# A change to a kernel

A Trainium2 kernel in Tile. Each change is traced through the code before it is run; then its result is given, and at the end why.

## The inputs

From the reference program:

~~~python
D_MODEL = 1024
BATCH = 1
SEQ = 1024
DEPTH = 2
PLE_DIM = 256
N_EVEN = (DEPTH + 1) // 2
N_ODD = DEPTH // 2
A_WIDTH = D_MODEL // 2
A_GROUPS = 4
A_GROUP_DIM = A_WIDTH // A_GROUPS
A_CHUNK = 128
B_HEADS = 4
B_HEAD_DIM = (D_MODEL // 2) // B_HEADS
B_WIDTH = B_HEADS * B_HEAD_DIM
B_CONV = 4
B_CHUNK = 64
C_HEADS = 8
C_HEAD_DIM = D_MODEL // (2 * C_HEADS)
C_VALUE_DIM = 2 * C_HEAD_DIM
Q_BLOCK = 128
D_FF = 4 * D_MODEL
EVEN_IN = 2 * A_WIDTH + 4 * B_WIDTH + 2 * B_HEADS
NORM_EPS = 1e-6
RES_SCALE = 0.5
kernel_name = 'hybrid_gmlp_gdn_diffattn_trunk'
_drawn_inputs = setup_inputs
def setup_inputs(seed: int = 0) -> dict:
    key = jax.random.key(seed)
    ks = jax.random.split(key, 32)
    f32 = jnp.float32
    def normal(k, shape, scale):
        return jax.random.normal(k, shape, f32) * scale
    def gain(k, shape):
        return 1.0 + 0.1 * jax.random.normal(k, shape, f32)
    dt = jnp.exp(jax.random.uniform(ks[9], (N_EVEN, B_HEADS), f32,
                                    minval=math.log(1e-3), maxval=math.log(1e-1)))
    return {
        'x': normal(ks[0], (BATCH, SEQ, D_MODEL), 1.0),
        'p': normal(ks[1], (DEPTH, BATCH, SEQ, PLE_DIM), 1.0),
        'ln_mix_e': gain(ks[2], (N_EVEN, D_MODEL)),
        'w_in_e': normal(ks[3], (N_EVEN, D_MODEL, EVEN_IN), D_MODEL ** -0.5),
        'gmlp_v_gain': gain(ks[4], (N_EVEN, A_WIDTH)),
        'gmlp_ws': normal(ks[5], (N_EVEN, A_GROUPS, A_CHUNK, A_CHUNK), A_CHUNK ** -0.5),
        'gmlp_bs': gain(ks[6], (N_EVEN, A_GROUPS, A_CHUNK)),
        'gdn_conv': normal(ks[7], (N_EVEN, B_CONV, 3 * B_WIDTH), B_CONV ** -0.5),
        'gdn_a_log': jnp.log(jax.random.uniform(ks[8], (N_EVEN, B_HEADS), f32, minval=1.0, maxval=16.0)),
        'gdn_dt_bias': dt + jnp.log(-jnp.expm1(-dt)),
        'gdn_out_gain': gain(ks[10], (N_EVEN, B_HEAD_DIM)),
        'w_out_e': normal(ks[11], (N_EVEN, A_WIDTH + B_WIDTH, D_MODEL), (A_WIDTH + B_WIDTH) ** -0.5 * RES_SCALE),
        'ln_mix_o': gain(ks[12], (N_ODD, D_MODEL)),
        'w_qkv_o': normal(ks[13], (N_ODD, D_MODEL, 3 * C_HEADS * C_VALUE_DIM), D_MODEL ** -0.5),
        'attn_q_gain': gain(ks[14], (N_ODD, C_HEAD_DIM)),
        'attn_k_gain': gain(ks[15], (N_ODD, C_HEAD_DIM)),
        'diff_lambda': normal(ks[16], (N_ODD, 4, C_HEAD_DIM), 0.1),
        'attn_sub_gain': gain(ks[17], (N_ODD, C_VALUE_DIM)),
        'w_out_o': normal(ks[18], (N_ODD, C_HEADS * C_VALUE_DIM, D_MODEL), (C_HEADS * C_VALUE_DIM) ** -0.5 * RES_SCALE),
        'ln_mlp': gain(ks[19], (DEPTH, D_MODEL)),
        'w_mlp1': normal(ks[20], (DEPTH, D_MODEL, D_FF), D_MODEL ** -0.5),
        'w_mlp2': normal(ks[21], (DEPTH, D_FF, D_MODEL), D_FF ** -0.5 * RES_SCALE),
        'ln_ple': gain(ks[22], (DEPTH, D_MODEL)),
        'w_ple_gate': normal(ks[23], (DEPTH, D_MODEL, D_MODEL), D_MODEL ** -0.5),
        'w_ple_proj': normal(ks[24], (DEPTH, PLE_DIM, D_MODEL), PLE_DIM ** -0.5 * RES_SCALE),
    }
def setup_inputs(seed=0):
    import zlib
    import numpy as np
    out = dict(_drawn_inputs(seed))
    spreads = {}
    factors = {'gmlp_v_gain': 3.496,
     'attn_q_gain': 3.067,
     'attn_k_gain': 3.262,
     'ln_ple': 5.002,
     'diff_lambda': 3.143}
    for name, (base, spread) in spreads.items():
        noise = np.random.default_rng([zlib.crc32(name.encode()), seed]).standard_normal(out[name].shape)
        drawn = base * np.exp(spread * noise) if base else spread * noise
        out[name] = __import__('jax').numpy.asarray(drawn.astype(out[name].dtype))
    for name, factor in factors.items():
        out[name] = (out[name] * factor).astype(out[name].dtype)
    return out
~~~

## The kernel

This version passes the check below. Parts that the changes do not touch are left out, as marked.

~~~python
import functools
import itertools
import math
from contextlib import ExitStack
import concourse.bass as bass
import concourse.tile as tile
from concourse import mybir
from concourse.masks import make_identity
F32 = mybir.dt.float32
F32R = mybir.dt.float32r
AF = mybir.ActivationFunctionType
ALU = mybir.AluOpType
AX = mybir.AxisListType
PSUM = bass.MemoryType.PSUM
DRAM = bass.MemoryType.DRAM
P = 128
D = 1024
S = 1024
KT = D // P
NT = S // P
HT = 512
EPS = 1e-6
TB = 4
RB = 8
AHEAD = 7
WB = 12
EARLY = 3000
LAG = 3
# ... lines 29 to 36 stand in the diff
    def __init__(self, tc):
        self.tc, self.engine = tc, tc.nc.tensor
        self.fill = False
        self.start(0)
    def start(self, lag):
        self.lag, self.last, self.before = lag, None, [None] * lag
        self.floor = None
    def slot(self):
        self.before.append(self.last)
    def behind(self, inst, mark):
        self.tc.add_manual_dep(inst.ins, mark, mybir.DependencyInfo(mybir.DependencyClass.NoSync, mybir.DependencyReason.DATA), reason="order of issue")
    def _next(self, inst):
# ... lines 49 to 53 left out
        if not self.fill:
# ... lines 55 to 57 left out
    def matmul(self, *a, **k):
        self._next(self.engine.matmul(*a, **k))
    def transpose(self, *a, **k):
        self._next(self.engine.transpose(*a, **k))
class Weight:
# ... lines 63 to 72 left out
    def load(self):
        ks = slice(len(self.raws) * self.per, min(self.nk, (len(self.raws) + 1) * self.per))
# ... lines 75 to 78 left out
    def at(self, k, cols=slice(None)):
        return [x[:, k % self.per, cols] for x in self.tiles[k // self.per]]
class Proj:
    def __init__(self, label, srcs, m, units, n, lo_engine=None):
        self.label, self.srcs, self.m, self.units, self.n, self.lo_engine = label, srcs, m, units, n, lo_engine
class Trunk:
    def __init__(self, tc, ctx):
        self.tc, self.nc = tc, tc.nc
        nc = self.nc
        self.cp = ctx.enter_context(tc.tile_pool(name="const", bufs=1))
        self.wp = ctx.enter_context(tc.tile_pool(name="w", bufs=2))
        self.hp = ctx.enter_context(tc.tile_pool(name="hs", bufs=1))
        self.tp = ctx.enter_context(tc.tile_pool(name="tmp", bufs=TB))
        self.sp = ctx.enter_context(tc.tile_pool(name="small", bufs=2))
        self.rp = ctx.enter_context(tc.tile_pool(name="region", bufs=1))
        self.ps = ctx.enter_context(tc.tile_pool(name="ps", bufs=2, space=PSUM))
        self.wide = ("mm",)
        self.dp = ctx.enter_context(tc.tile_pool(name="dram", bufs=1, space=DRAM))
        self.n = self.turn = 0
        self.pe = Ordered(tc)
        self.ident = self.cp.tile([P, P], F32, name="ident")
        make_identity(nc, self.ident)
        self.identr = self.cp.tile([P, P], F32R, name="identr")
        nc.vector.tensor_copy(self.identr, self.ident)
# ... lines 103 to 112 left out
    def tmp(self, cols=HT):
        t = self.tp.tile([P, HT], F32, tag="t", name=self.nm("t"))
        return t if cols == HT else t[:, :cols]
    def slot(self, tag, shape, dt=F32, name="s"):
        return self.rp.tile(shape, dt, tag=tag, name=self.nm(name))
    def aux(self, shape, tag, name):
        return self.ps.tile(shape, F32, tag=tag, name=self.nm(name))
    def mm_ps(self):
        self.turn += 1
        return self.aux([P, HT], self.wide[self.turn % len(self.wide)], "mm")
# ... lines 123 to 133 left out
    def stream(self, projs, first=None):
        def load(j):
            if j < len(projs):
                return Weight(self, projs[j].srcs, KT, projs[j].m, projs[j].lo_engine)
        nxt, later = first or load(0), []
        nxt.split()
        for j, cur in enumerate(projs):
            w, nxt = nxt, load(j + 1)
            for u, after in enumerate(cur.units(w)):
                for f in later:
                    f()
                later = [after] if after else []
                if nxt:
                    nxt.split(min(4, u * 4 // cur.n + 1))
                elif u >= cur.n - 1:
                    while later:
                        later.pop()()
                yield
    def mm3(self, ps, a, b, first, last, more=False):
        mm = functools.partial(self.pe.matmul, skip_group_check=more)
        mm(ps, lhsT=a[0], rhs=b[0], start=first, stop=False)
        mm(ps, lhsT=a[0], rhs=b[1], start=False, stop=False)
        mm(ps, lhsT=a[1], rhs=b[0], start=False, stop=last)
    def new_hs(self):
        self.hs_new = [[None] * KT, [None] * KT]
# ... lines 159 to 162 left out
    def split(self, src, hi, lo, lo_engine=None):
        self.nc.scalar.copy(hi, src)
        (lo_engine or self.nc.vector).tensor_tensor(lo, src, f32(hi), ALU.subtract)
        return hi, lo
    def put_h(self, k, half, h, gain):
        nc = self.nc
        hi, lo = self.hs_parts(half, k)
        nc.scalar.activation(hi, h, AF.Copy, scale=gain)
        nc.vector.scalar_tensor_tensor(lo, h, gain, f32(hi), ALU.mult, ALU.subtract)
        self.hs_new[half][k] = (hi, lo)
    def add_square(self, half, h):
# ... lines 174 to 177 left out
        else:
            sq = self.tmp()
# ... lines 180 to 184 left out
    def rms(self, half, sqs, ms=None, rows=True):
# ... lines 186 to 195 left out
        if rows:
            pb = self.aux_ps()
            for t in range(4):
                self.pe.matmul(pb[:, t * P : (t + 1) * P], lhsT=r[:, t : t + 1].to_broadcast([P, P]), rhs=self.ident, start=True, stop=True)
# ... lines 200 to 202 left out
    def mlp(self, x, x_tags, gain, w1, w2, gain_next, h_dram, p):
# ... lines 204 to 213 left out
        def operands():
            t3 = []
            for k in range(4):
                for m in (k, 4 + k):
                    self.normed(x[1][m], m, 1, gain)
                tt(x12[k], x22[k], x12[k], ALU.subtract)
                t3.append(self.split(x12[k], *self.hs_parts(1, k)))
            t2 = large(("A4", "A5"))
            for k in range(4):
                tt(x11[k], x12[k], x11[k], ALU.add)
                self.split(x11[k], *t2[k])
            t1s = []
            def make_t4():
                for k in range(4):
                    tt(x21[k], x21[k], x11[k], ALU.subtract)
                t4 = [self.split(x21[k], *t) for k, t in enumerate(large((x_tags[1][0], x_tags[0][0])))]
                t1s.extend(tt(self.tmp(), x22[k], x11[k], ALU.subtract) for k in range(4))
# ... lines 231 to 234 left out
            return t3, t2, make_t4, make_t1
# ... lines 236 to 239 left out
        def block(c, r, k):
            out = []
            for i in range(2):
                out.append(self.raw(2, 256))
                r0, c0 = (4 * k + 2 * i) * P, c * 512 + r * 256
                nc.sync.dma_start(out[i], w1[r0 : r0 + 2 * P, c0 : c0 + 256].rearrange("(k p) m -> p k m", p=P))
            return out
        def product(raws, b, ps=None):
# ... lines 248 to 336 left out
        t3, t2, make_t4, make_t1 = operands()
# ... lines 338 to 346 left out
        acc = [[accs[2 * h + m // 4][:, m % 4] for h in range(2)] for m in range(KT)]
# ... lines 348 to 381 left out
        def product2(n, ps=None, beside={}):
# ... lines 383 to 405 left out
        ps = product2(1, beside={8: (1, 0)})
# ... lines 407 to 409 left out
        ps = product2(6)
        for q in range(4):
            tt(u[q], u[q], ps[q], ALU.add)
        ps = product2(5, beside={4: (0, 4), 8: (0, 0), 12: (1, 4)})
# ... lines 414 to 422 left out
        ps = product2(7)
# ... lines 424 to 431 left out
        ps = product2(2)
# ... lines 433 to 461 left out
    def ple(self, pT, acc, wg, wpj, gain_next, h_dram):
        nc = self.nc
        gates = []
        def close():
# ... lines 466 to 472 left out
            t2 = self.tmp()
# ... lines 474 to 542 left out
    def load_x(self, rows, half, gain, h_dram):
# ... lines 544 to 546 left out
        def keep(k, ps):
            xt = self.slot(f"c{k % 4}", [P, HT], F32, "xt")
# ... lines 549 to 599 left out
    def attention(self, w_qkv, w_out, gain_next, h_dram):
# ... lines 601 to 615 left out
        def proj(label, srcs, t2s, evac):
            def units(w):
                for t2 in t2s:
                    ps = self.mm_ps()
                    for i in range(2):
                        h, c = tok(2 * t2 + i)
                        for k in range(KT):
                            self.mm3(ps[:, 256 * i : 256 * (i + 1)], [x[:, c] for x in hs[h][k]], w.at(k), k == 0, k == KT - 1)
                            if k == 3 or (k == 7 and i == 0):
                                yield None
                    yield evac(t2, ps)
            n = 256 // len(srcs)
            return Proj(label, [(ap, i * n) for i, ap in enumerate(srcs)], 256, units, 4 * len(t2s), nc.gpsimd)
        def proj_qk(hd, qk):
            def evac(t2, ps):
# ... lines 631 to 640 left out
                def scale():
# ... lines 642 to 692 left out
        class Block:
# ... lines 694 to 726 left out
            def transpose(me):
                me.aT = []
                for c in range((me.n + HT - 1) // HT):
                    k0, k1 = 4 * c, min(me.b + 1, 4 * c + 4)
                    pt = self.aux([P, HT], "tr", "tr")
                    for k in range(k0, k1):
                        self.pe.transpose(pt[:, (k - k0) * P : (k - k0 + 1) * P], me.lg[0][:, k * P : (k + 1) * P], self.ident)
                    me.aT.append(self.slot(next(aT_tag), [P, HT], F32, "aT"))
                    nc.scalar.copy(me.aT[c][:, : (k1 - k0) * P], pt[:, : (k1 - k0) * P])
            def value(me):
# ... lines 737 to 749 left out
                bs = slice(4 * hf, 4 * hf + 4)
                c0 = self.sp.tile([P, 4], F32, tag="c0", name=self.nm("c0"))
# ... lines 752 to 789 left out
        fill = self.stream(projs)
# ... lines 791 to 847 left out
    def mix_part(self, h, n, w_out, h_dram):
        nc = self.nc
        cols = slice(h * HT, (h + 1) * HT)
        for m in range(KT):
            if m % 2 == 0:
                w = self.weight(w_out[0 : n * P, m * P : (m + 2) * P], n, 256)
            res = self.tmp()
            nc.sync.dma_start(res, h_dram[m, :, cols])
            ps = self.mm_ps()
            for k in range(n):
                self.mm3(ps, w.at(k, slice((m % 2) * P, (m % 2 + 1) * P)), self.mixed[h][k], k == 0, k == n - 1)
# ... lines 859 to 861 left out
            nc.sync.dma_start(h_dram[m, :, cols], res)
    def mix_out(self, h, acc, w_out, h_dram, gain_next, k0=0):
        nc = self.nc
        cols = slice(h * HT, (h + 1) * HT)
        n = KT - k0
        wide = 256 if n == KT else 512
        for m in range(KT):
            ml = m % (wide // P)
            if ml == 0:
                w = self.weight(w_out[k0 * P :, m * P : m * P + wide], n, wide, per=512 // wide)
            a = acc(m)
            nc.sync.dma_start(a, h_dram[m, :, cols])
            ps = self.mm_ps()
            for k in range(n):
                if h == 1 and k0 and (m, k) == (6, 0):
                    self.pe.floor = self.rb_mark
                self.mm3(ps, w.at(k, slice(ml * P, (ml + 1) * P)), self.mixed[h][k0 + k], k == 0, k == n - 1)
                self.pe.floor = None
                if k < n - 1:
                    yield
            nc.vector.tensor_tensor(a, a, ps, ALU.add)
            self.add_square(h, a)
            nc.sync.dma_start(h_dram[m, :, cols], a)
            yield
        self.sqs_last = self.sqs[h]
        if h == 0:
            self.rb[0] = self.rms(0, self.sqs[0])[1]
            self.rb_mark = self.pe.mark
            lows = []
            for m in range(KT):
                a = acc(m)
                inst = nc.vector.scalar_tensor_tensor(a, a, gain_next[:, m : m + 1], self.rb[0], ALU.mult, ALU.mult)
                if m > 1:
                    self.pe.behind(inst, lows[m - 2])
                hi, lo = self.hs_new[0][m] = self.hs_parts(0, m)
                nc.scalar.copy(hi, a)
                lows.append(nc.vector.tensor_tensor(lo, a, f32(hi), ALU.subtract).ins.name)
        yield
# ... lines 900 to 902 left out
    def even_mix(self, first, rows_of_rest, rest_of_x, w_in, ws, bs, conv, a_log, dt_bias, v_gain, o_gain, masks, w_out, gain_next, h_dram):
        nc = self.nc
        NC = NT
        G = 4
        HD = 128
# ... lines 908 to 911 left out
        def carve(shape, i=1):
# ... lines 913 to 915 left out
            assert used[i] <= 512
# ... lines 917 to 924 left out
        self.mixed = [[None] * KT, [None] * KT]
        def rt(t):
            return r[t // 4][:, t % 4 : t % 4 + 1]
        aux = self.aux
        def flat(ap):
            return ap.rearrange("p a b -> p (a b)")
# ... lines 931 to 934 left out
        z_dram = self.dp.tile([NC, P, 512], F32, name="z_dram")
        small = {n: carve([P, NC, G]) for n in ("hb", "beta", "g", "nbe")}
        ba = carve([P, NC, 8])
        eg = carve([P, 3, NC, G])
        ec, dec, etot = eg[:, 0], eg[:, 1], eg[:, 2]
# ... lines 940 to 944 left out
        og = carve([P, HD])
        wT = self.slot("c9", [P, G, P], F32, "wT")
        tails = carve([P, 12, 3])
        state = self.slot("c7", [P, G, HD], F32, "state")
        nc.vector.memset(state, 0.0)
        def gates():
            nc.scalar.activation(nea, nea, AF.Exp)
            nc.scalar.activation(hb, ba[:, :, 0:4], AF.Tanh, scale=0.5)
            nc.vector.tensor_scalar(beta, hb, 0.5, 0.5, ALU.mult, ALU.add)
            nc.vector.tensor_scalar(hb, beta, 0.5, None, ALU.mult)
            y, e = small["nbe"], g
# ... lines 956 to 962 left out
            for i, ms in enumerate(((U,), (V,), (U, V))):
                for m in ms:
                    self.pe.matmul(pg[:, i], lhsT=m, rhs=flat(g), start=m is ms[0], stop=m is ms[-1])
            nc.scalar.activation(eg.rearrange("p a c h -> p a (c h)"), pg, AF.Exp)
            nc.vector.tensor_copy(flat(gsum), pg[:, 0])
            self.split(flat(gsum), flat(gparts[:, 0]), flat(gparts[:, 1]))
            nc.vector.tensor_scalar(flat(nsum), pg[:, 0], -1.0, None, ALU.mult)
        def spatial_weights():
            wsr = self.tmp().rearrange("p (g t) -> p g t", g=G)
            nc.sync.dma_start(wsr, ws.rearrange("g t s -> t g s"))
            pt = aux([P, G, P], "aux", "pws")
            for i in range(G):
                self.pe.transpose(pt[:, i], wsr[:, i], self.ident)
            nc.vector.tensor_tensor(wT, pt, bc(U, G, 1), ALU.mult)
        qkv_lo, z_lo, uv_lo = nc.vector, nc.vector, nc.vector
        qkv, made = {}, set()
        def proj_qkv(i, j, hfs):
            def units(w):
                for hf in hfs:
                    if (i, hf) not in qkv:
                        qkv[i, hf] = self.slot(f"A{i + 3 * hf}", [P, G, HT], F32, "qkv")
                    first = (i, hf, j) == (1, 0, 0)
                    pss = [self.mm_ps() for _ in range(2)] if first else []
                    for k, ml in itertools.product(range(KT), range(2)) if first else ():
                        self.mm3(pss[ml], w.at(k, slice(ml * P, (ml + 1) * P)), hs_first[k], k == 0, k == KT - 1)
                        if k < KT - 1:
                            yield None
                    for ml in range(2):
                        m = i * 4 + j * 2 + ml
                        ps = pss[ml] if first else self.mm_ps()
                        for k in range(0 if first else KT):
                            self.mm3(ps, w.at(k, slice(ml * P, (ml + 1) * P)), hs[hf][k], k == 0, k == KT - 1)
                            if k < KT - 1:
                                yield None
                        cx = self.slot(f"c{10 + m % 2}", [P, 3 + HT], F32, "cx")
                        if hf:
                            nc.vector.tensor_copy(cx[:, 0:3], tails[:, m])
                        else:
                            nc.vector.memset(cx[:, 0:3], 0.0)
                        nc.vector.tensor_tensor(cx[:, 3:], ps, rb[hf], ALU.mult)
                        if not hf:
                            nc.vector.tensor_copy(tails[:, m], cx[:, HT : HT + 3])
                        y = self.tmp()
                        nc.scalar.activation(y, cx[:, 3:], AF.Copy, scale=conv[:, 3, m : m + 1])
                        for tap in range(3):
                            nc.vector.scalar_tensor_tensor(y, cx[:, tap : tap + HT], conv[:, tap, m : m + 1], y, ALU.mult, ALU.add)
                        th = self.tmp()
                        nc.scalar.activation(th, y, AF.Tanh, scale=0.5)
                        nc.vector.scalar_tensor_tensor(qkv[i, hf][:, m % 4], th, 1.0, y, ALU.add, ALU.mult)
                        made.add((i, hf, m % 4))
                        yield None
            c0 = 1024 + i * 512 + j * 256
            return Proj("qkv", [(w_in[:, c0 : c0 + 256], 0)], 256, units, 16 * len(hfs), qkv_lo)
        def proj_tok(label, w, t2, done):
            wide = w.m > 256
            ps = [] if wide else [self.mm_ps()]
            for i in range(2):
                t = 2 * t2 + i
                c = slice((t % 4) * P, (t % 4 + 1) * P)
                if wide:
                    ps.append(self.mm_ps())
                o = ps[i][:, 0:264] if wide else ps[0][:, 256 * i : 256 * (i + 1)]
                for k in range(KT):
                    self.mm3(o, [x[:, c] for x in hs[t // 4][k]], w.at(k), k == 0, k == KT - 1)
                    if k % 2 and (k < 7 or i == 0):
                        yield None
            yield done(ps if wide else [ps[0][:, 0:256], ps[0][:, 256:512]])
        def proj_z(j):
            def units(w):
                for t2 in range(4):
                    def done(ps):
                        z = self.tmp() if j else self.slot(f"c{2 + t2 % 2}", [P, HT], F32, "z")
                        for i in range(2):
                            if j == 0:
                                nc.vector.tensor_scalar(ba[:, 2 * t2 + i], ps[i][:, 256:264], rt(2 * t2 + i), None, ALU.mult)
                            nc.scalar.activation(z[:, i * 256 : (i + 1) * 256], ps[i][:, 0:256], AF.Copy, scale=rt(2 * t2 + i))
                        th = self.tmp() if j else self.slot(f"c{4 + t2 % 2}", [P, HT], F32, "z")
                        nc.scalar.activation(th, z, AF.Tanh, scale=0.5)
                        nc.vector.scalar_tensor_tensor(z, th, 1.0, z, ALU.add, ALU.mult)
# ... lines 1042 to 1076 stand in the diff
                    t = 2 * t2 + i
                    x = gv[:, t].rearrange("p (g d) -> p g d", d=HD)
                    nc.vector.tensor_reduce(mean[:, i], x, AX.X, ALU.add)
                    nc.vector.tensor_scalar(mean[:, i], mean[:, i], 1.0 / HD, None, ALU.mult)
                    nc.gpsimd.tensor_tensor(x, x, bc(mean[:, i], HD), ALU.subtract)
                    sq = self.tmp()
                    nc.scalar.activation(sq, gv[:, t], AF.Square)
                    nc.vector.tensor_reduce(var[:, i], sq.rearrange("p (g d) -> p g d", d=HD), AX.X, ALU.add)
                nc.vector.tensor_scalar(var, var, 1.0 / HD, EPS, ALU.mult, ALU.add)
                rv = self.sp.tile([P, 8], F32, tag="lrv", name=self.nm("rv"))
                nc.gpsimd.tensor_tensor(rv, flat(var), self.mhalf[:, 0:8], ALU.pow)
                for i in range(2):
# ... lines 1089 to 1112 stand in the diff
            nc.scalar.copy(hi, flat(pt))
            nc.vector.tensor_tensor(lo, flat(pt), f32(hi), ALU.subtract)
            self.mixed[hf][k] = (hi, lo)
        def put_b(hf):
            assert len(closed) >= 4 * (hf + 1)
            for i in range(G):
                pt = self.mm_ps().rearrange("p (t i) -> p t i", i=P)
                for t in range(4):
                    self.pe.transpose(pt[:, t], qkv[0, hf][:, i, t * P : (t + 1) * P], self.ident)
                put_ab(hf, 4 + i, pt)
                yield
        spill = self.dp.tile([NC, 3, P, G * P], F32, name="spill")
        diag = self.dp.tile([NC, G, 4, 32, 32], F32, name="diag")
        solved = self.dp.tile([P, 1024], F32, name="solved")
        nbe = small["nbe"]
        def part(i, c):
            hf = c // 4
            assert all((i, hf, m) in made for m in range(G))
            return qkv[i, hf][:, :, slice((c % 4) * P, (c % 4 + 1) * P)]
# ... lines 1132 to 1139 left out
        def keep(c, i, t):
            nc.sync.dma_start(spill[c, i], flat(t))
        def fetch(c, i, t):
            nc.sync.dma_start(flat(t), spill[c, i])
            return t
        def ahead(c):
# ... lines 1146 to 1150 left out
            for own, other in ((gsum, 1), (nsum, -1)):
                e = self.slot(("c6", "d0")[c % 2] if other > 0 else f"c{2 + c % 2}", [P, G, P], F32, "dec")
                for h in range(G):
                    nc.scalar.activation(e[:, h], pd[:, h], AF.Exp, scale=-float(other), bias=own[:, c, h : h + 1])
                nc.gpsimd.affine_select(e, e, pattern=[[0, G], [-other, P]], base=0, channel_multiplier=other, compare_op=ALU.is_gt if other > 0 else ALU.is_ge, fill=0.0)
                out.append(e)
            am, du = out
            keep(c, 1, du)
            k = part(1, c)
            pt = aux([P, G, P], "tr", "pk")
            for h in range(G):
                self.pe.transpose(pt[:, h], k[:, h], self.ident)
            rk = inverse_length(pt, "rk", self.slot(f"c{4 + c % 2}", [P, G, HD], F32, "sq"))
            kt = self.slot(f"c{c % 2}", [P, G, HD], F32, "kt")
            for h in range(G):
# ... lines 1166 to 1174 stand in the diff
            for h in range(G):
                self.pe.matmul(pp[:, h], lhsT=k[:, h], rhs=k[:, h], start=True, stop=True)
            for h in range(G):
                nc.vector.scalar_tensor_tensor(am[:, h], pp[:, h], sc[:, h : h + 1], am[:, h], ALU.mult, ALU.mult)
            for b in range(4):
                z = slice(32 * b, 32 * b + 32)
                nc.sync.dma_start(diag[c, :, b].rearrange("h i j -> i h j"), am[z, :, z])
            keep(c, 0, am)
            yield
# ... lines 1184 to 1198 stand in the diff
        mid, ch = {}, {}
        def prep(c):
            k, v = part(1, c), part(2, c)
            kt = fetch(c, 2, self.slot(f"c{c % 2}", [P, G, HD], F32, "kt"))
            du = fetch(c, 1, self.slot(f"c{2 + c % 2}", [P, G, P], F32, "dec"))
            pt = aux([P, G, P], "tr", "pv")
            for h in range(G):
                self.pe.transpose(pt[:, h], v[:, h], self.ident)
            vb = v
            for h in range(G):
                nc.scalar.activation(vb[:, h], pt[:, h], AF.Copy, scale=hb[:, c, h : h + 1])
# ... lines 1210 to 1212 left out
            for h in range(G):
                self.pe.transpose(pt[:, h], q[:, h], self.ident)
            rq = inverse_length(pt, "rq", self.slot(("d0", "c6")[c % 2], [P, G, HD], F32, "sq"))
# ... lines 1216 to 1221 left out
            mid[c] = [k, kt, vb, nbe[:, c], q, qk, rq]
            yield
        def inverse(c):
# ... lines 1225 to 1228 left out
            x64 = inv[0:64, 2:4].rearrange("p a h t -> p (a h t)").rearrange("p (h t) -> p h t", h=G)
            nc.gpsimd.memset(x64[0:32, :, 32:64], 0.0)
            for b in range(4):
                z = slice(32 * b, 32 * b + 32)
                nc.sync.dma_start(xs[z], src[b])
                if b < 2:
                    nc.sync.dma_start(x64[z, :, z], src[b])
            xst = inv[:, 1]
            nc.vector.transpose(flat(xst), flat(xs))
            xt = self.slot(f"c{4 + c % 2}", [P, G, P], F32, "xt")
            nc.gpsimd.memset(xt, 0.0)
            for b in range(4):
                z = slice(32 * b, 32 * b + 32)
                nc.vector.tensor_copy(xt[z, :, z], xst[z])
            yield
            py = aux([P, G, 32], "tr", "py")
            for h in range(G):
                for b in (0, 2):
                    z0, z1 = slice(32 * b, 32 * b + 32), slice(32 * b + 32, 32 * b + 64)
                    self.pe.matmul(py[z0, h], lhsT=am[z1, h, z0], rhs=xst[z1, h], start=True, stop=True)
            yt = inv[:, 4]
            for b in (0, 2):
                nc.scalar.copy(yt[32 * b : 32 * b + 32], py[32 * b : 32 * b + 32])
            yield
            pz = aux([P, 2, G, 32], "tr", "pz")
            for h in range(G):
                for b in (0, 2):
                    z0 = slice(32 * b, 32 * b + 32)
                    self.pe.matmul(pz[z0, 0, h], lhsT=xs[z0, h], rhs=yt[z0, h], start=True, stop=True)
# ... lines 1258 to 1265 stand in the diff
                self.pe.matmul(py[:, h], lhsT=am[64:P, h, 0:64], rhs=xt[64:P, h, 64:P], start=True, stop=True)
            yt = inv[0:64, 6:8].rearrange("p a h t -> p (a h t)").rearrange("p (h t) -> p h t", h=G)
            nc.scalar.copy(yt, py)
            yield
# ... lines 1270 to 1276 stand in the diff
            xt = ch.pop(c)
            k, kt, vb, nbe, q, qk, rq = mid.pop(c)
            pk = aux([P, G, HD], "sc", "pks")
            for h in range(G):
                self.pe.matmul(pk[:, h], lhsT=k[:, h], rhs=st[:, h], start=True, stop=True)
            for h in range(G):
                nc.vector.scalar_tensor_tensor(vb[:, h], pk[:, h], nbe[:, h : h + 1], vb[:, h], ALU.mult, ALU.add)
            po = aux([P, G, HD], "sc", "po1")
# ... lines 1285 to 1287 left out
            nc.vector.tensor_tensor(o, po, bc(ec[:, c], HD), ALU.mult)
            yield
            pv = aux([P, G, HD], "sc", "pvn")
            for h in range(G):
                self.pe.matmul(pv[:, h], lhsT=xt[:, h], rhs=vb[:, h], start=True, stop=True)
# ... lines 1293 to 1295 left out
            if c < NC - 1:
                pu = aux([P, G, HD], "sc", "pst")
                for h in range(G):
                    self.pe.matmul(pu[:, h], lhsT=kt[:, h], rhs=vn[:, h], start=True, stop=True)
                st2 = self.slot(f"c{7 + (c + 1) % 2}", [P, G, HD], F32, "state")
# ... lines 1301 to 1303 left out
            po = aux([P, G, HD], "sc", "po2")
# ... lines 1305 to 1309 left out
        def emit_out(c, o, vn, rq):
            sq = vn
            nc.scalar.activation(sq, o, AF.Square)
            so = self.sp.tile([P, G], F32, tag="so", name=self.nm("so"))
            nc.vector.tensor_reduce(so, sq, AX.X, ALU.add)
            nc.vector.tensor_tensor(so, so, rq, ALU.mult)
            nc.vector.tensor_tensor(so, so, rq, ALU.mult)
            nc.vector.tensor_scalar(so, so, 1.0 / (HD * HD), EPS, ALU.mult, ALU.add)
            fo = self.sp.tile([P, G], F32, tag="fo", name=self.nm("fo"))
            nc.gpsimd.tensor_tensor(fo, so, self.mhalf[:, 0:G], ALU.pow)
# ... lines 1320 to 1341 stand in the diff
        def pump(n):
            nonlocal done
            self.pe.fill = True
            while done < n:
                next(fill, None)
                done += 1
                if done % 5 == 0:
                    next(rest_of_x, None)
            self.pe.fill = False
        pump(2)
        self.wide = ("mm", "sc")
# ... lines 1353 to 1355 left out
        for t, ap in ((dtb, dt_bias), (nea, a_log), (og, o_gain)):
            nc.scalar.dma_start(t, ap.partition_broadcast(P))
# ... lines 1358 to 1364 left out
        def run(g, slot=True):
# ... lines 1366 to 1369 left out
        def out():
            with self.tc.high_priority(EARLY):
                while outs:
                    emit_out(*outs.pop(0))
# ... lines 1374 to 1376 left out
        def chunk(st, inv, front, n, parts=SLOTS):
            gens = dict(s=st, i=inv, p=front)
            for what, units in zip(parts, share(n, len(parts))):
# ... lines 1380 to 1382 left out
                pump(done + units)
# ... lines 1384 to 1387 left out
        for i, n in enumerate(share(FILLA, NC + 1)):
# ... lines 1389 to 1393 left out
            pump(done + n)
        for n in share(FILLB, 10):
            run(solver, False)
            self.pe.slot()
            pump(done + n)
        run(solver, False)
        self.wide = ("mm",)
        invs = [inverse(c) for c in range(NC)] + [none]
        run(invs[0], False)
        f0 = prep(0)
        chunk(none, invs[0], f0, FILLC, ("ip", "i", "i", "i", ""))
        chunk(none, none, f0, 0, ("p", "p"))
# ... lines 1406 to 1412 stand in the diff
        for _ in fill:
            pass
        for _ in put_b(1):
            pass
def trunk(tc, x, p, ln_mix_e, w_in_e, gmlp_v_gain, gmlp_ws, gmlp_bs, gdn_conv, gdn_a_log, gdn_dt_bias, gdn_out_gain,
          w_out_e, ln_mix_o, w_qkv_o, attn_q_gain, attn_k_gain, diff_lambda, attn_sub_gain, w_out_o, ln_mlp, w_mlp1,
          w_mlp2, ln_ple, w_ple_gate, w_ple_proj, masks, out):
    with ExitStack() as ctx:
        T = Trunk(tc, ctx)
        nc = tc.nc
        h_dram = T.dp.tile([KT, P, S], F32, name="h_dram")
        xs = x[0].rearrange("(h u t p) f -> h u p t f", h=2, u=2, p=P)
        def rows(half):
            tiles = [T.slot(("A1", "A2", "A4", "A5")[2 * half + u], [P, 2, D], F32, "x") for u in range(2)]
            for c in range(2):
                for u in range(2):
                    nc.sync.dma_start(tiles[u][:, :, c * HT : (c + 1) * HT], xs[half, u, :, :, c * HT : (c + 1) * HT])
                if half == 0:
                    first.load()
            return [tiles[t // 2][:, t % 2] for t in range(4)]
        cols = T.cp.tile([P, P], F32, name="cols")
        vr = T.tmp()
        nc.scalar.dma_start(vr[0:8, 0:P], ln_mix_e[0].rearrange("(k p) -> k p", p=P))
        first = Weight(T, [(w_in_e[0][:, 1536:1792], 0)], KT, 256)
        x0 = rows(0)
        pt = T.aux_ps()
        T.pe.transpose(pt[:, 0:8], vr[0:8, 0:P], T.ident[0:8, 0:8])
# ... lines 1440 to 1444 left out
        for _ in T.load_x(x0, 0, gain[0], h_dram):
            pass
        x1 = []
        def rows_of_rest():
            x1.extend(rows(1))
            vr = T.tmp()
# ... lines 1451 to 1457 left out
            T.pe.transpose(pt[:, 0:P], vr[:, 0:P], T.ident)
            nc.vector.tensor_copy(cols[:, 8:], pt[:, 8:P])
        rest = T.load_x(x1, 1, gain[0], h_dram)
        T.even_mix(first, rows_of_rest, rest, w_in_e[0], gmlp_ws[0], cols[:, 96:100], conv, gdn_a_log[0], gdn_dt_bias[0], gmlp_v_gain[0], gdn_out_gain[0], masks, w_out_e[0], gain[1], h_dram)
        T.attn_consts(attn_q_gain[0], attn_k_gain[0], diff_lambda[0], attn_sub_gain[0], lam_init)
        for layer in range(2):
            T.wide = ("mm", "tr")
            accs = [None] * 4
            def acc_of(m, h):
                i = 2 * h + m // 4
                if accs[i] is None:
                    accs[i] = T.slot(f"A{i}", [P, 4, HT], F32, "acc")
                return accs[i][:, m % 4]
            if layer:
                T.new_hs()
                for _ in T.mix_out(0, lambda m: acc_of(m, 0), w_out_o[0], h_dram, gain[4], KA[0]):
                    pass
            for _ in T.mix_out(1, lambda m: acc_of(m, 1), (w_out_e, w_out_o)[layer][0], h_dram, gain[3 * layer + 1], KA[1] * layer):
                pass
            x = [[acc_of(m, 0) for m in range(KT)] if layer else T.x0, [acc_of(m, 1) for m in range(KT)]]
            T.wide = ("mm", "tr", "aux", "sc")
            acc, pT = T.mlp(x, (("A0", "A1") if layer else ("A1", "A0"), ("A2", "A3")), gain[3 * layer + 1], w_mlp1[layer], w_mlp2[layer], gain[3 * layer + 2], h_dram, p[layer, 0])
            T.wide = ("mm", "tr")
            if layer:
                T.ple_out(pT, acc, w_ple_gate[1], w_ple_proj[1], out[0])
                break
            T.ple(pT, acc, w_ple_gate[0], w_ple_proj[0], gain[3], h_dram)
            T.wide = ("mm",)
            T.attention(w_qkv_o[0], w_out_o[0], gain[4], h_dram)
# ... lines 1487 to 1498 left out
def kernel(**inputs):
# ... lines 1500 to 1502 left out
    from concourse import mybir as _mybir
    from concourse.bass_utils import run_bass_kernel_spmd as _run
# ... lines 1505 to 1517 left out
~~~

## The check

Each version is built for the chip and then run in the instruction-level simulator with its race detector on. The run must end, and the outputs must be finite and agree with the reference within bounds. A version can fail by a data race, a semaphore race, a deadlock, NaN or inf, wrong values, a read of memory that it has not written, or a refusal by the build. The simulator fills memory that was never written with NaN and refuses most reads of bytes that still belong to an earlier tile. Tile gives a tile its slot at its first write; tiles of one tag take their slots in the order in which the code first writes them, while other ready work may be reordered; a deadlock over slots is found when the kernel is built. The race detector takes semaphore waits and drains, with what follows from them, as order. Queue order serves between TensorE's matmuls and transposes, except in the row-tile case below; on another engine it does not order a compute instruction's write after an earlier compute instruction's read, whatever the distance. It also counts as data races, when nothing orders them, two engines on one PSUM bank and 32-partition quadrant, reads included; two matmuls from different row tiles of one tiling mode into one bank and quadrant; and two Pool instructions in which different Q7 cores both read or both write the same 16 partitions, the cores being counted from each operand's start partition. A wait on an engine's compute instruction covers its earlier compute instructions. Most reads of SBUF or PSUM bytes last written under another tensor's name are refused, padding included.

## Change 1, to the kernel above

~~~diff
--- before.py
+++ after.py
@@ -29,8 +29,8 @@
 KA = (6, 5)
 MARKS = ((64, 50), (192, 144), (223, 168))
 TAIL = 220
-FILLA, FILLB, FILLC = 48, 30, 34
-FILLS = (16, 16, 16, 7, 28, 28, 28, 28)
+FILLA, FILLB, FILLC = 48, 48, 32
+FILLS = (32, 32, 32, 32, 28, 28, 28, 28)
 def f32(ap):
     return ap.bitcast(F32)
 class Ordered:
@@ -1042,35 +1042,32 @@
                         nc.gpsimd.tensor_tensor(z.rearrange("p (a d) -> p a d", d=HD), z.rearrange("p (a d) -> p a d", d=HD), bc(og, 4, 1), ALU.mult)
                         nc.sync.dma_start(z_dram[2 * t2 : 2 * t2 + 2, :, j * 256 : (j + 1) * 256].rearrange("t p f -> p t f"), z.rearrange("p (t f) -> p t f", t=2))
                     yield from proj_tok("z", w, t2, done)
+                made.add(f"z{j}")
             srcs = [(w_in[:, 2560 + j * 256 : 2816 + j * 256], 0)] + ([(w_in[:, 3072:3080], 256)] if j == 0 else [])
             return Proj("z", srcs, 264 if j == 0 else 256, units, 32, z_lo)
-        def proj_uv(hf):
-            g = {}
-            def tile_(col, j):
-                def units(w):
-                    if j == 0:
-                        g[col] = self.slot((("A1", "A2"), ("A2", "A0"))[col > 0][hf], [P, 4, 512], F32, "guv")
-                    for t2 in range(2):
-                        def done(ps):
-                            for i in range(2):
-                                nc.scalar.activation(g[col][:, 2 * t2 + i, j * 256 : (j + 1) * 256], ps[i], AF.Gelu_apprx_tanh, scale=rt(4 * hf + 2 * t2 + i))
-                            if j == 1:
-                                if col:
-                                    norm_v(t2)
-                                else:
-                                    gate(t2)
-                        yield from proj_tok(f"uv{hf}", w, 2 * hf + t2, done)
-                    if j == 1 and col == 0:
-                        yield from put_a()
-                        if hf == 0:
-                            yield from put_b(0)
-                c0 = col + j * 256
-                return Proj(f"uv{hf}", [(w_in[:, c0 : c0 + 256], 0)], 256, units, 16, uv_lo)
-            def norm_v(t2):
-                gv = g[512]
-                if t2 == 0:
-                    g["vg"] = self.slot("c10", [P, 512], F32, "vg")
-                    nc.sync.dma_start(g["vg"], v_gain.partition_broadcast(P))
+        uv_dram = self.dp.tile([2, NT, P, 512], F32, name="uv_dram")
+        def proj_uv(col, j, start=None):
+            def units(w):
+                if start:
+                    start()
+                for t2 in range(4):
+                    def done(ps):
+                        t = self.tmp()
+                        for i in range(2):
+                            nc.scalar.activation(t[:, 256 * i : 256 * (i + 1)], ps[i], AF.Gelu_apprx_tanh, scale=rt(2 * t2 + i))
+                        nc.sync.dma_start(uv_dram[col, 2 * t2 : 2 * t2 + 2, :, j * 256 : (j + 1) * 256].rearrange("t p f -> p t f"), t.rearrange("p (t f) -> p t f", t=2))
+                    yield from proj_tok("uv", w, t2, done)
+            c0 = col * 512 + j * 256
+            return Proj("uv", [(w_in[:, c0 : c0 + 256], 0)], 256, units, 32, uv_lo)
+        guv = {}
+        def norm_v(hf):
+            assert len(closed) >= 4
+            gv = guv[1, hf] = self.slot(("A2", "A0")[hf], [P, 4, 512], F32, "guv")
+            vg = self.slot("c10", [P, 512], F32, "vg")
+            nc.sync.dma_start(vg, v_gain.partition_broadcast(P))
+            for t2 in range(2):
+                ts = slice(2 * t2, 2 * t2 + 2)
+                nc.sync.dma_start(gv[:, ts], uv_dram[1, 4 * hf + 2 * t2 : 4 * hf + 2 * t2 + 2].rearrange("t p f -> p t f"))
                 mean = self.sp.tile([P, 2, G], F32, tag="lmean", name=self.nm("mean"))
                 var = self.sp.tile([P, 2, G], F32, tag="lvar", name=self.nm("var"))
                 for i in range(2):
@@ -1089,24 +1086,24 @@
                     t = 2 * t2 + i
                     x = gv[:, t].rearrange("p (g d) -> p g d", d=HD)
                     nc.vector.tensor_tensor(x, x, bc(rv[:, 4 * i : 4 * i + 4], HD), ALU.mult)
-                    nc.gpsimd.tensor_tensor(gv[:, t], gv[:, t], g["vg"], ALU.mult)
-            def gate(t2):
-                gv, gu = g[512], g[0]
-                for t in (2 * t2, 2 * t2 + 1):
-                    ps = self.mm_ps().rearrange("p (g d) -> p g d", d=HD)
-                    for i in range(G):
-                        self.pe.matmul(ps[:, i], lhsT=wT[:, i], rhs=gv[:, t, i * HD : (i + 1) * HD], start=True, stop=True)
-                    for i in range(G):
-                        a = gu[:, t, i * HD : (i + 1) * HD]
-                        nc.vector.scalar_tensor_tensor(a, ps[:, i], bs[:, i : i + 1], a, ALU.add, ALU.mult)
-            def put_a():
+                    nc.gpsimd.tensor_tensor(gv[:, t], gv[:, t], vg, ALU.mult)
+        def gate(hf):
+            gu, gv = self.slot(("A1", "A2")[hf], [P, 4, 512], F32, "guv"), guv[1, hf]
+            nc.sync.dma_start(gu, uv_dram[0, 4 * hf : 4 * hf + 4].rearrange("t p f -> p t f"))
+            for t in range(4):
+                ps = self.mm_ps().rearrange("p (g d) -> p g d", d=HD)
                 for i in range(G):
-                    pt = self.mm_ps().rearrange("p (t i) -> p t i", i=P)
-                    for t in range(4):
-                        self.pe.transpose(pt[:, t], g[0][:, t, i * HD : (i + 1) * HD], self.ident)
-                    put_ab(hf, i, pt)
-                    yield
-            return [tile_(col, j) for col in (512, 0) for j in range(2)]
+                    self.pe.matmul(ps[:, i], lhsT=wT[:, i], rhs=gv[:, t, i * HD : (i + 1) * HD], start=True, stop=True)
+                for i in range(G):
+                    a = gu[:, t, i * HD : (i + 1) * HD]
+                    nc.vector.scalar_tensor_tensor(a, ps[:, i], bs[:, i : i + 1], a, ALU.add, ALU.mult)
+                yield
+            for i in range(G):
+                pt = self.mm_ps().rearrange("p (t i) -> p t i", i=P)
+                for t in range(4):
+                    self.pe.transpose(pt[:, t], gu[:, t, i * HD : (i + 1) * HD], self.ident)
+                put_ab(hf, i, pt)
+                yield
         def put_ab(hf, k, pt):
             hi = self.hp.tile([P, HT], F32R, tag=f"hi{hf}{k}", name=self.nm("ahi"))
             lo = self.hp.tile([P, HT], F32R, tag=f"lo{hf}{k}", name=self.nm("alo"))
@@ -1166,9 +1163,9 @@
                 nc.scalar.activation(kt[:, h], pt[:, h], AF.Copy, scale=dec[:, c, h : h + 1])
             keep(c, 2, kt)
             sc = self.sp.tile([P, G], F32, tag="sc", name=self.nm("sc"), bufs=3)
-            nc.vector.tensor_tensor(sc, rk, rk, ALU.mult)
+            nc.vector.scalar_tensor_tensor(sc, rk, -1.0, rk, ALU.mult, ALU.mult)
             nc.vector.tensor_tensor(sc, sc, beta[:, c], ALU.mult)
-            nc.vector.scalar_tensor_tensor(nbe[:, c], sc, -1.0, ec[:, c], ALU.mult, ALU.mult)
+            nc.vector.tensor_tensor(nbe[:, c], sc, ec[:, c], ALU.mult)
             nc.vector.tensor_tensor(hb[:, c], hb[:, c], rk, ALU.mult)
             yield
             pp = aux([P, G, P], "aux", "pkk")
@@ -1184,15 +1181,15 @@
         def solve():
             work = self.slot("A3", [P, 2, 32, 32], F32, "work")
             a, x = work[:, 0], work[:, 1]
-            nc.sync.dma_start(flat(a), diag.rearrange("c h b i j -> (c h b) (i j)"))
-            nc.scalar.activation(flat(x), flat(a), AF.Copy, scale=-1.0)
+            for y in (x, a):
+                nc.sync.dma_start(flat(y), diag.rearrange("c h b i j -> (c h b) (i j)"))
             nc.vector.memset(flat(x)[:, 0 : 1024 : 33], 1.0)
             t = self.slot("B", [P, 256], F32, "outer")
             for j in range(1, 31):
                 n = 31 - j
                 o = t[:, 0 : n * j].rearrange("p (i n) -> p i n", n=j)
                 nc.vector.tensor_tensor(o, a[:, j + 1 :, j : j + 1].to_broadcast([P, n, j]), x[:, j : j + 1, 0:j].to_broadcast([P, n, j]), ALU.mult)
-                nc.vector.tensor_tensor(x[:, j + 1 :, 0:j], x[:, j + 1 :, 0:j], o, ALU.subtract)
+                nc.vector.tensor_tensor(x[:, j + 1 :, 0:j], x[:, j + 1 :, 0:j], o, ALU.add)
                 if j % 3 == 0:
                     yield
             nc.sync.dma_start(solved, flat(x))
@@ -1258,8 +1255,8 @@
                 self.pe.matmul(pz[32:64, 1, h], lhsT=yt[0:32, h], rhs=xs[0:32, h], start=True, stop=True)
             for b in (0, 2):
                 z0, z1 = slice(32 * b, 32 * b + 32), slice(32 * b + 32, 32 * b + 64)
-                nc.vector.tensor_scalar(xt[z0, :, z1], pz[z0, 0], -1.0, None, ALU.mult)
-            nc.vector.tensor_scalar(x64[32:64, :, 0:32], pz[32:64, 1], -1.0, None, ALU.mult)
+                nc.vector.tensor_copy(xt[z0, :, z1], pz[z0, 0])
+            nc.vector.tensor_copy(x64[32:64, :, 0:32], pz[32:64, 1])
             yield
             py = aux([64, G, 64], "tr", "py")
             for h in range(G):
@@ -1270,7 +1267,7 @@
             pz = aux([64, G, 64], "tr", "pz")
             for h in range(G):
                 self.pe.matmul(pz[:, h], lhsT=x64[:, h], rhs=yt[:, h], start=True, stop=True)
-            nc.vector.tensor_scalar(xt[0:64, :, 64:P], pz, -1.0, None, ALU.mult)
+            nc.vector.tensor_copy(xt[0:64, :, 64:P], pz)
             ch[c] = xt
             yield
         def step(c, st):
@@ -1320,22 +1317,32 @@
             nc.vector.scalar_tensor_tensor(fo, fo, HD ** -0.5, rq, ALU.mult, ALU.mult)
             for h in range(G):
                 nc.scalar.activation(o[:, h], o[:, h], AF.Copy, scale=fo[:, h : h + 1])
+            assert "z1" in made
             nc.sync.dma_start(vn, z_dram[c].rearrange("p (h d) -> p h d", d=HD))
             nc.gpsimd.tensor_tensor(o, o, vn, ALU.mult)
             closed.append(c)
-        def mix_first():
+        def mixing():
             t = []
             def acc(m):
                 if m % 4 == 0 and len(t) == m // 4:
                     t.append(self.slot(("A1", "A0")[m // 4], [P, 4, HT], F32, "acc"))
                 return t[m // 4][:, m % 4]
+            yield from gate(0)
+            yield from put_b(0)
+            norm_v(1)
             self.new_hs()
-            yield from self.mix_out(0, acc, w_out, h_dram, gain_next)
+            mix = self.mix_out(0, acc, w_out, h_dram, gain_next)
+            yield from itertools.islice(mix, 4 * KT)
+            yield from gate(1)
+            yield from mix
             self.x0 = [acc(m) for m in range(KT)]
         states = [state]
-        uv0, uv1 = proj_uv(0), proj_uv(1)
-        fill = itertools.chain(self.stream([proj_qkv(1, 0, (0,)), proj_qkv(2, 0, (0,)), proj_qkv(1, 1, (0, 1)), proj_z(0), proj_qkv(1, 0, (1,)), proj_qkv(2, 1, (0, 1)),
-                            proj_z(1), proj_qkv(0, 0, (0,)), proj_qkv(0, 1, (0, 1)), proj_qkv(0, 0, (1,)), proj_qkv(2, 0, (1,)), *uv0, *uv1], first), mix_first())
+        fill = itertools.chain(self.stream([
+            proj_qkv(1, 0, (0,)), proj_qkv(2, 0, (0,)), proj_qkv(1, 1, (0, 1)), proj_z(0),
+            proj_qkv(1, 0, (1,)), proj_qkv(2, 1, (0, 1)),
+            proj_uv(1, 0), proj_qkv(0, 0, (0,)), proj_qkv(0, 1, (0, 1)),
+            proj_z(1), proj_qkv(0, 0, (1,)), proj_qkv(2, 0, (1,)), proj_uv(1, 1), proj_uv(0, 0),
+            proj_uv(0, 1, lambda: norm_v(0))], first), mixing())
         closed = []
         outs = []
         done = 0
@@ -1406,7 +1413,8 @@
         for c in range(NC):
             run(invs[c + 1], False)
             chunk(step(c, states[c]), invs[c + 1], prep(c + 1) if c + 1 < NC else none, FILLS[c])
-            out()
+            if "z1" in made:
+                out()
         self.pe.start(0)
         while outs:
             emit_out(*outs.pop(0))
~~~

### Trace

1. Hunks in order.
 - Constants: `FILLB` 30 to 48, `FILLC` 34 to 32, first four `FILLS` to 32.
 - `proj_z` adds `"z0"`/`"z1"` to `made`. `proj_uv` now spills to the DRAM tile `uv_dram`, through `tmp` tiles and the mm PSUM ring.
 - `norm_v(hf)` loads A2 or A0, with `vg` in c10. `gate(hf)` loads A1 or A2 and includes the former `put_a`.
 - `ahead`: `sc` becomes negative and `nbe` is formed without the -1.
 - `solve`: two DMAs fill `x` and `a` in A3; the update uses add.
 - `inverse`: three negating evacuations from `pz` become `tensor_copy`.
 - `emit_out` asserts `"z1" in made`. `mixing` replaces `mix_first`, the stream is reordered, and `out()` is conditional.

2. Unit counts. `proj_tok` yields 4 for i=0, 3 for i=1, then the `done` yield: 8 per t2, so 32 for z and uv, as declared. `proj_qkv` gives 16 per half. Cumulative ends: 16, 32, 64, z0 96, k second half 112, v 144, uv(1,0) 176, q 192, q(0,1) 224, z1 256, q 272, v 288, uv(1,1) 320, uv(0,0) 352, uv(0,1) 384.

3. Where does the pump stand at each phase? `pump(2)` is printed; lines 1358 to 1364, which pump further, are left out. `gates` needs `ba`, complete at unit 96. A start of 96 makes the earlier version reach 96+48+30+34=208, the end of the half-0 q, and 208+55=263, just before the first A2 write of the old uv at 264. The new counts from 96 are 144, 192, 224, then 256, 288, 320, 352, 380, 408, 436, 464. These fall exactly on projection ends, so 96 is consistent, though not printed.

4. Does `assert len(closed) >= 4` in `norm_v(0)` hold? `start()` runs on call 353. Chunk c=3 ends at 352, then `out()` runs, so call 353 belongs to c=4. `"z1"` is added when the generator resumes on call 257; after c=0 (256) it is absent and `out()` is skipped. After c=1 chunks 0 and 1 are emitted, after c=2 chunk 2, after c=3 chunk 3. `closed` is 4 at call 353. A hidden start one unit later would leave three closed and raise the assertion; this is the narrowest margin, and the constants point away from it.

5. Does every `part` find its data? `prep(0)` starts at 192: half-0 k ended at 48 and half-0 v at 128. The q read comes later in `prep`, and half-0 q is complete at 208, before the `("p", "p")` chunk at 224. The lines between are left out, but in the earlier schedule half-0 q also appeared only at 208. `prep(4)` runs in c=3 from 320: half-1 q ends at 272 and half-1 v at 288. Closed.

6. Does A3 conflict between `solve` and `qkv[0, 1]` (tag `A{0+3}`)? The solver is drained by `run(solver, False)` at 192; the half-1 q tile is first written after 208. The slot is requested after the last read, the DMA into `solved`.

7. Does skipping `out()` after c=0 risk a slot cycle? `rq(0)` must live until `emit_out(0)`, coded after chunk 1, in which `prep(2)` writes `rq(2)`. With the `sp` default of two buffers (the allocation in `inverse_length` is left out), `rq(2)` would wait for `emit_out(0)`. That needs `o`, `vn` and `rq` of chunk 0, and z1, whose final units are in chunk 0. Its own tags `so` and `fo` are requested only there. Nothing in it needs `rq(2)` or later, and other ready work may be reordered. No cycle; a delay at most.

8. `uv_dram`: who writes each byte first? `norm_v` reads `uv_dram[1]`, both 256-column halves: uv(1,0) at 176 and uv(1,1) at 320, for all four t2, hence all eight tiles. `gate(0)` runs after the stream ends, with uv(0,0) and uv(0,1) complete. The tile carries its name through writes and reads, and Tile tracks these dependencies. The shapes match: `uv_dram[col, 2 * t2 : 2 * t2 + 2, :, ...]` is [2, 128, 256] rearranged to p t f, against `t` viewed as [128, 2, 256].

9. A slots in `mixing`, traced.
 - A2: `qkv[2, 0]`, then gv(0) after four closings, then gu(1). gv(0) is last read by the `gate(0)` matmuls, before gu(1).
 - A1: `qkv[1, 0]`, last used by `emit_out(3)`, then gu(0) from unit 385, then acc 0..3 after `gate(0)` has transposed gu.
 - A0: `qkv[0, 0]`, read by `put_b(0)`, then gv(1), then acc 4..7.
 Could acc(4) be claimed before gv(1) is read? `mix_out` yields 7+1 per m, so `islice(mix, 4 * KT)` takes 32 and stops at the end of m=3. `acc(4)` is called only on the next resume, after `gate(1)`. Closed by that slice.

10. Does `mix_out(0)` have its operands? `mixed[0][0..3]` come from `gate(0)` and 4..7 from `put_b(0)`, both before it. `put_ab(1, i)` reuses the hi1/lo1 tags; the last `hs[1]` read is in uv(0,1), before 384. `new_hs` only replaces Python lists, and `put_ab` allocates directly from `hp`.

11. Do tmp and c10 order a wait loop? `norm_v(0)`'s `sq` tiles precede the uv(0,1) tmps. They wait for gv, hence for `step(3)`, whose work precedes c=4. A stalled PE fill therefore waits only on earlier work. c10 follows the cx tiles, whose last projection ended at 288.

12. Signs. `sc` = -rk²·beta, so `am` = -A, and `nbe` = sc·ec equals the former -rk²·beta·ec. The diag blocks hold -A. `x` starts as -A with a unit diagonal, as before; `o` = (-A)x is added instead of Ax being subtracted. In `inverse` each `pz` carries one factor of `am`, through `yt`, so the former -1 is already inside all three copies. The fetch of `am` is left out, but spill slot 0 holds the same negated tile.

13. Legality. `tensor_copy` reads one PSUM operand and writes SBUF on the same engine and partitions as the replaced `tensor_scalar`. The Trainium skill allows VectorE at most one PSUM tensor input; that holds. In `solve` both DMAs write whole 1024-element rows; the one into `x` comes before the `memset` on `x`, which Tile orders.

14. PE and banks: gate and transposes use whole mm tiles. The Trainium skill on PSUM requires engines kept apart by bank and quadrant; Tile's tracking covers each tile, and two live tiles never share a bank. No new row-tile pairing appears.

15. No certain fault was found. The riskiest access is the first write of gv(0) into A2, which needs `step(3)` before it; it is closed by `assert len(closed) >= 4` together with 224+4·32=352. The remaining doubts are the hidden start of 96 and the buffers of `rq`. The forecast is a pass.

Verdict before the run: it passes the check (chance of passing: 80 in 100).

### Result

The version passed the check.

## Why change 1 passed

A near version produced NaN or inf:

~~~text
NonfiniteError: uv_dram_234 has 65536 nan elements, 50%
~~~

From that version to this one:

~~~diff
--- before.py
+++ after.py
@@ -1063,11 +1063,10 @@
         def norm_v(hf):
             assert len(closed) >= 4
-            gu, gv = guv[hf] = [self.slot(t, [P, 4, 512], F32, "guv") for t in (("A1", "A2"), ("A2", "A0"))[hf]]
+            gv = guv[1, hf] = self.slot(("A2", "A0")[hf], [P, 4, 512], F32, "guv")
             vg = self.slot("c10", [P, 512], F32, "vg")
             nc.sync.dma_start(vg, v_gain.partition_broadcast(P))
             for t2 in range(2):
                 ts = slice(2 * t2, 2 * t2 + 2)
-                for col, g in ((1, gv), (0, gu)):
-                    nc.sync.dma_start(g[:, ts], uv_dram[col, 4 * hf + 2 * t2 : 4 * hf + 2 * t2 + 2].rearrange("t p f -> p t f"))
+                nc.sync.dma_start(gv[:, ts], uv_dram[1, 4 * hf + 2 * t2 : 4 * hf + 2 * t2 + 2].rearrange("t p f -> p t f"))
                 mean = self.sp.tile([P, 2, G], F32, tag="lmean", name=self.nm("mean"))
                 var = self.sp.tile([P, 2, G], F32, tag="lvar", name=self.nm("var"))
@@ -1090,5 +1089,6 @@
                     nc.gpsimd.tensor_tensor(gv[:, t], gv[:, t], vg, ALU.mult)
         def gate(hf):
-            gu, gv = guv[hf]
+            gu, gv = self.slot(("A1", "A2")[hf], [P, 4, 512], F32, "guv"), guv[1, hf]
+            nc.sync.dma_start(gu, uv_dram[0, 4 * hf : 4 * hf + 4].rearrange("t p f -> p t f"))
             for t in range(4):
                 ps = self.mm_ps().rearrange("p (g d) -> p g d", d=HD)
~~~

The easiest break is reading `uv_dram` column 0 too early. `norm_v(0)` runs as the `start` of `proj_uv(0, 1, lambda: norm_v(0))`, before that projection writes columns 256 to 511 of `uv_dram[0]`. By then column 1 is whole: `proj_uv(1, 0)` ended at unit 176 and `proj_uv(1, 1)` at 320. Column 0 has only its first 256 columns, from `proj_uv(0, 0)`, ended at 352.

The passing version keeps it right with `nc.sync.dma_start(gu, uv_dram[0, 4 * hf : 4 * hf + 4]...)` inside `gate`. `mixing()` is chained after the stream, so `gate(0)` starts at call 385, after the last write of `uv_dram` at unit 384.

The near version loaded both columns in `norm_v`, through `for col, g in ((1, gv), (0, gu))`. One such read covers 2 × 128 × 512 = 131072 elements. Half of each row was unwritten, 65536 elements, which is the message's "65536 nan elements, 50%" on `uv_dram_234`. The deciding rule is the stated check that never-written memory holds NaN; the order comes from the code. Tile can order a read after writes already traced, but not after a write issued later.

On a chip. No chip run of this version is shown, and a pass in the simulator leaves that open.

The trace in hindsight. The forecast was right. Step 8 decided it: column 1 is complete before `norm_v`, column 0 before `gate(0)`. Step 15 ranked the A2 write as riskiest; step 8 had closed the place where the near version failed.

Step 10 slips in "the last `hs[1]` read is in uv(0,1), before 384": `proj_tok` issues the matmuls for k = 6 and 7 of i = 1 in call 384 itself. It is harmless, since `gate(0)` starts at 385. Step 3 overstates "These fall exactly on projection ends": 144 to 352 do, but 380 lies inside `proj_uv(0, 1)`, and 408, 436 and 464 lie past the stream's end at 384.

Steps 3 and 4 rested on an inferred start of 96, and steps 5, 7, 11 and 12 partly on left-out lines. The pass shows that both asserts and the `rq` slots hold on the built schedule; it does not print the start.

To carry over. When a projection's output is spilled to DRAM by column halves and reloaded whole, list the unit that writes each half and check that the reload is traced after the last one, especially when a callback issues it before its own projection's writes.
